# Two stacked blocks mixing recurrence, differential, sparse, chunked and cross attention

A Trainium2 kernel in Tile, and a series of changes to it. Each change is traced through the code, then its result is given.

The kernel keeps the residual in eight SBUF tiles `h`, runs two layers of a first block, then two layers of a second block whose token mixer is driven step by step from `STEPS2`. Weights arrive by DMA on the sync queue, and weights and activations are split into a high and a low F32R part, so that `mm3` forms a product from three matmuls accumulated in one PSUM bank. ScalarE and VectorE evacuate and split the results, GpSimd does side sums and memsets, and `attend` with `turn` forms a softmax tile and transposes it through PSUM. In the second block's mixer, `bank` sends every second `tr` request to the single `bc` bank, and a background generator interleaves the top-k rounds with other steps. All ordering comes from the framework's tracking of tile accesses and from the number of slots each tag has.

## The inputs

The reference program's inputs, by name, type and shape:

~~~text
x: float32 [1, 512, 1024]
meta_tokens: float32 [16, 1024]
norm_mix_g: float32 [2, 1024]
w_in: float32 [2, 1024, 2560]
q_norm_g: float32 [2, 64]
k_norm_g: float32 [2, 64]
lambda_q1: float32 [2, 64]
lambda_k1: float32 [2, 64]
lambda_q2: float32 [2, 64]
lambda_k2: float32 [2, 64]
subln_g: float32 [2, 128]
conv_w: float32 [2, 4, 512]
conv_b: float32 [2, 512]
w_rg: float32 [2, 8, 64, 64]
b_rg: float32 [2, 512]
w_ig: float32 [2, 8, 64, 64]
b_ig: float32 [2, 512]
lru_L: float32 [2, 512]
rec_norm_g: float32 [2, 512]
w_out: float32 [2, 1024, 1024]
norm_ffn_g: float32 [2, 1024]
w_gu: float32 [2, 1024, 5632]
w_down: float32 [2, 2816, 1024]
mem_2: float32 [1, 256, 1024]
positions_2: int32 [1, 512]
w_in_2: float32 [2, 1024, 2728]
conv_w_2: float32 [2, 3, 256]
rel_bias_2: float32 [2, 6, 192]
w_mix_out_2: float32 [2, 1024, 1024]
ln1_g_2: float32 [2, 1024]
ln1_b_2: float32 [2, 1024]
w_mq_2: float32 [2, 1024, 1024]
w_mkv_2: float32 [2, 1024, 2048]
w_mo_2: float32 [2, 1024, 1024]
ln2_g_2: float32 [2, 1024]
ln2_b_2: float32 [2, 1024]
w_ff1_2: float32 [2, 1024, 4096]
w_ff2_2: float32 [2, 4096, 1024]
ln3_g_2: float32 [2, 1024]
ln3_b_2: float32 [2, 1024]
~~~

## The kernel

This version passes the check below. Parts that the changes do not touch are left out, as marked.

~~~python
import itertools
import math
from contextlib import ExitStack
import concourse.bass as bass
import concourse.tile as tile
from concourse import mybir
from concourse._compat import with_exitstack
F32 = mybir.dt.float32
F32R = mybir.dt.float32r
BF = mybir.dt.bfloat16
I32 = mybir.dt.int32
AF = mybir.ActivationFunctionType
OP = mybir.AluOpType
AX = mybir.AxisListType
D = 1024
S = 512
NM = 16
T = S + NM
FF1 = 2816
FF2 = 4096
SWAP = [i + 8 if i < 8 else i - 8 if i < 16 else i for i in range(32)]
G_MIX, G_FFN, QG, KG, SUB, CW, CB, BRG, BIG, LRU, RECG, LAM = 0, 8, 16, 17, 18, 19, 35, 39, 43, 47, 51, 55
N_PAR1 = 59
C_ID, C_BLK, C_MASK = 0, 128, 130
C_COS = C_MASK + 240
C_SIN = C_COS + T
C_INV = C_SIN + T
N_CST = C_INV + 4
LN_G, LN_B, CW2 = 0, 24, 48
N_PAR2 = 54
ALPHA = 4.0 ** 0.25
TWO_PI = (6.28125, float.fromhex("0x1.fb4p-10"), 2 * math.pi - 6.28125 - float.fromhex("0x1.fb4p-10"))
SWAP4 = [i + 4 if i < 4 else i - 4 if i < 8 else i for i in range(32)]
RSQRT = (0.7235756368277992, -0.8286977591370136, 0.7162484347877347, -0.6910104446405826)
LOW = -1e30
TAKEN = -3e38
@with_exitstack
def both_blocks(ctx: ExitStack, tc: tile.TileContext, xT, cst, par1, w1in, w1out, w1gu, w1dn, wgate,
                memT, pos, par2, rel, w2in, w2mix, w2mq, w2mkv, w2mo, w2f1, w2f2, out):
    nc = tc.nc
    consts = ctx.enter_context(tc.tile_pool(name="consts", bufs=1))
    wpool = ctx.enter_context(tc.tile_pool(name="w", bufs=1))
    res = ctx.enter_context(tc.tile_pool(name="res", bufs=1))
    psum = ctx.enter_context(tc.tile_pool(name="psum", bufs=1, space=bass.MemoryType.PSUM))
    BANKS = {"mm": 3, "sc": 2, "tr": 1, "av": 1, "bc": 1}
    EXTRA = {"mix1": None, "ff1": None, "mix2": "tr", "cross": "tr", "ff2": None}
    extra, turns = None, {}
    ALL = [(0, 264), (264, 528)]
    REAL = [(16, 528)]
    h = []
    for k in range(8):
        h.append(res.tile([128, T], F32, name=f"h{k}"))
    cs = consts.tile([128, C_COS], F32)
    ct = consts.tile([128, N_CST - C_COS], F32)
    xa = [(res.tile([128, T], F32R, name=f"xh{k}"), res.tile([128, T], F32R, name=f"xl{k}")) for k in range(8)]
    ident = cs[:, C_ID:C_ID + 128]
    blk = cs[:, C_BLK:C_BLK + 2]
    ones = consts.tile([128, 128], F32)
    nc.vector.memset(ones, 1.0 / D)
    one2 = consts.tile([128, 2], F32)
    nc.vector.memset(one2, 1.0)
    ident_b = consts.tile([128, 128], BF)
    mask_b = consts.tile([128, 240], BF)
    cos1, sin1 = ct[:, :T], ct[:, T:2 * T]
    inv = ct[:, 2 * T:]
    def f(ap):
        return ap.bitcast(F32)
    def weight(src, kt=8):
        raw = wpool.tile([128, 8, 128], F32, name="wraw", bufs=3)
        nc.sync.dma_start(raw[:, :kt], src)
        hi = wpool.tile([128, 8, 128], F32R, name="whi", bufs=3)
        nc.scalar.copy(hi[:, :kt], raw[:, :kt])
        lo = wpool.tile([128, 8, 128], F32R, name="wlo", bufs=3)
        nc.vector.tensor_sub(lo[:, :kt], raw[:, :kt], f(hi[:, :kt]))
        return hi, lo
    def mm3(ps, wh, wl, xh, xl, first, last):
        nc.tensor.matmul(ps, wh, xh, start=first, stop=False)
        nc.tensor.matmul(ps, wh, xl, start=False, stop=False)
        nc.tensor.matmul(ps, wl, xh, start=False, stop=last)
    def bank(name):
        n = turns[name] = turns.get(name, 0) + 1
        if name == extra and n % (BANKS[name] + 1) == 0:
            name = "bc"
        return psum.tile([128, 512], F32, name=name, bufs=BANKS[name])
    def share(part):
        nonlocal extra
        extra = EXTRA[part]
    def proj(w, xs, spans):
        got = []
        for a, b in spans:
            ps = bank("mm")
            for k, (xh, xl) in enumerate(xs):
                mm3(ps[:, :b - a], w[0][:, k], w[1][:, k], xh[:, a:b], xl[:, a:b], k == 0, k == len(xs) - 1)
            got.append((ps[:, :b - a], a, b))
        return got
    def split(hi, lo, x):
        nc.scalar.copy(hi, x)
        nc.vector.tensor_sub(lo, x, f(hi))
    def pieces(p, hi, lo, scale):
        nc.scalar.activation(hi, p, AF.Copy, scale=scale)
        nc.vector.scalar_tensor_tensor(lo, p, scale, f(hi), op0=OP.mult, op1=OP.subtract)
    def rsqrt(pool, v, rows, n):
        y = pool.tile([128, 16], F32, name="nwy", bufs=3)
        t = pool.tile([128, 16], F32, name="nwt", bufs=3)
        v, y, t = v[:rows, :n], y[:rows, :n], t[:rows, :n]
        nc.vector.tensor_scalar(y.bitcast(I32), v.bitcast(I32), -0.5, 1597463007.0, op0=OP.mult, op1=OP.add)
        u = pool.tile([128, 16], F32, name="nwu", bufs=3)[:rows, :n]
# ... lines 108 to 115 left out
    def rnorm(pool, xs, a, b, rhs, n, eps):
        c = rhs.shape[1]
        ch = 88 if (b - a) % 88 == 0 else 128
        J = (b - a) // ch
        ps = bank("av")
        for j in range(J):
            for e, x in enumerate(xs):
                nc.tensor.matmul(ps[:ch, 2 * j:2 * j + 2], x[:, a + ch * j:a + ch * j + ch], rhs[:, :2], start=e == 0,
                                 stop=e == len(xs) - 1)
        v = pool.tile([128, 16], F32, name="nwv", bufs=3)
        nc.vector.tensor_scalar(v[:ch, :2 * J], ps[:ch, :2 * J], 1.0 / n, eps, op0=OP.mult, op1=OP.add)
        y = rsqrt(pool, v, ch, 2 * J)
        got = []
        per = J if J * ch <= 512 else J // 2
        if rhs is blk:
            rep = pool.tile([128, 12, 64], F32, name="nrep", bufs=1)
            nc.scalar.copy(rep[:ch, :2 * J], y[:, :, None].to_broadcast([ch, 2 * J, 64]))
        for j0 in range(0, J, per):
            ps = bank("bc")
            for j in range(j0, j0 + per):
                src = rep[:ch, 2 * j:2 * j + 2].rearrange("p a b -> p (a b)") if rhs is blk else \
                    y[:, 2 * j:2 * j + 1].to_broadcast([ch, 128])
                nc.tensor.transpose(ps[:, ch * (j - j0):ch * (j - j0 + 1)], src, ident[:ch, :ch])
            got.append((ps[:, :ch * per], a + ch * j0, a + ch * (j0 + per)))
        return got
    def sumsq(pool, tiles, a, b):
        acc = pool.tile([128, T], F32, name="ss_acc", bufs=1)
        sq = pool.tile([128, T], F32, name="ss_sq", bufs=1)
        for i, t in enumerate(tiles):
            o = sq if i else acc
            nc.gpsimd.tensor_mul(o[:, a:b], t[:, a:b], t[:, a:b])
            if i:
                nc.gpsimd.tensor_add(acc[:, a:b], acc[:, a:b], sq[:, a:b])
        return [acc]
    WOUT = ((0, 1, 2, 3, 4, 5, 6, 7),)
    BYDVE = ("d3", "A20", "d1", "A21")
    PAIRS, HEAD = 4, (4, 2, 3)
    TOPK = (1, 2, 3)
    STEPS2 = ('H', 'I', 'i1', 'i2', 'i3', 'Q1', 'Q0', 'Q2', 'C0', 'd0', 'A00', 'C1', 'A01', 'p', 'A10', 'A11', 'C2', 'v0', 'd2', 'v1', 'p', 'p', 'd3', 'A20', 'd1', 'A21')
    STEPS1 = ("q01", "a0", "q2", "a1", "g01", "q3", "a2", "g2", "a3", "g3")
    QROWS = [(0, 16)] + [(16 + 128 * i, 144 + 128 * i) for i in range(4)]
    KEYS = [128, 256, 384, 512, 528]
    for l in range(2):
        share("mix1")
        lam_init = 0.8 - 0.6 * math.exp(-0.3 * l)
        late = REAL if l == 1 else ALL
        l0 = late[0][0]
        with ExitStack() as lay:
            small = lay.enter_context(tc.tile_pool(name="small", bufs=1))
            par = small.tile([128, N_PAR1], F32)
            nc.sync.dma_start(par, par1[l])
            def col(c):
                return par[:, c:c + 1]
            def prep(gain, a, b):
                for k in range(8):
                    hi, lo = xa[k]
                    nc.scalar.activation(hi[:, a:b], h[k][:, a:b], AF.Copy, scale=col(gain + k))
                    nc.vector.scalar_tensor_tensor(lo[:, a:b], h[k][:, a:b], col(gain + k), f(hi[:, a:b]),
                                                   op0=OP.mult, op1=OP.subtract)
# ... lines 175 to 183 left out
            if l == 0:
                with tc.tile_pool(name="first", bufs=1) as fp:
                    acc = fp.tile([128, T], F32)
                    for k in range(8):
                        sq = fp.tile([128, T], F32, name="sq", bufs=3)
                        nc.scalar.activation(sq if k else acc, h[k], AF.Square)
                        if k:
                            nc.vector.tensor_add(acc, acc, sq)
                    rows = rnorm(small, [acc], 0, T, one2, D, 1e-6)
            else:
                rows = rnorm(small, sumsq(small, h, 0, T), 0, T, one2, D, 1e-6)
            rbc = small.tile([128, T], F32, name="rbc", bufs=1)
            for p, a, b in rows:
                nc.scalar.copy(rbc[:, a:b], p)
            lt = small.tile([128, 8], F32)
# ... lines 199 to 201 left out
            nc.tensor.matmul(ps[:, :2], ones, lt[:, 0:2], start=True, stop=True)
            nc.scalar.activation(lt[:, 2:4], ps[:, :2], AF.Exp, scale=float(D))
            nc.vector.tensor_sub(lt[:, 4:5], lt[:, 3:4], lt[:, 2:3])
            nc.vector.tensor_scalar(lt[:, 5:6], lt[:, 4:5], -lam_init, None, op0=OP.add)
            neglam = lt[:, 5:6]
            gs = small.tile([128, 10], F32)
# ... lines 208 to 210 left out
            lc = small.tile([128, 9, 4], F32)
            L = par[:, LRU:LRU + 4]
            nc.scalar.activation(lc[:, 0], L, AF.Abs)
            nc.scalar.activation(lc[:, 1], lc[:, 0], AF.Exp, scale=-1.0)
            nc.vector.tensor_scalar(lc[:, 2], lc[:, 1], 2.0, None, op0=OP.add)
            nc.vector.reciprocal(lc[:, 2], lc[:, 2])
# ... lines 217 to 227 left out
            with ExitStack() as mixer:
                actb = mixer.enter_context(tc.tile_pool(name="actb", bufs=1))
                at = mixer.enter_context(tc.tile_pool(name="at", bufs=1))
                with ExitStack() as recs:
                    rec = recs.enter_context(tc.tile_pool(name="rec", bufs=1, side="right"))
                    wg = wpool.tile([128, 8, 128], F32, name="wraw", bufs=3)
                    nc.sync.dma_start(wg, wgate[l])
                    wgh = rec.tile([128, 8, 128], F32R)
                    wgl = rec.tile([128, 8, 128], F32R)
# ... lines 237 to 240 left out
                    for i in range(4):
                        w = weight(w1in[l, 12 + i]) if i or w0 is None else w0
                        xr = rec.tile([128, T + 3], F32, name="xr", bufs=1)
# ... lines 244 to 246 left out
                        xc = rec.tile([128, T], F32, name="xc", bufs=1)
# ... lines 248 to 251 left out
                        xch = rec.tile([128, T], F32R, name="xch", bufs=1)
                        xcl = rec.tile([128, T], F32R, name="xcl", bufs=1)
                        split(xch, xcl, xc)
                        rg = rec.tile([128, T], F32, name="rg", bufs=1)
                        ig = rec.tile([128, T], F32, name="ig", bufs=1)
# ... lines 257 to 264 left out
                        d = rec.tile([128, T], F32, name="d", bufs=1)
# ... lines 266 to 274 left out
                        hh = at.tile([128, T], F32, name=f"hh{i}", bufs=1)
# ... lines 276 to 278 left out
                odd = odds.enter_context(tc.tile_pool(name="odd", bufs=1, side="right"))
                heads, mix = {}, [None] * 8
                def qkv(hd):
                    pool = at if hd % 2 == 0 else odd
                    qs = pool.tile([128, 2, T], F32R, name="qs", bufs=1)
                    k1 = pool.tile([128, 2, T], F32R, name="k1", bufs=1)
                    k2 = pool.tile([128, 2, T], F32R, name="k2", bufs=1)
                    for m, gain, spans in ((4 + hd, col(KG), ALL), (hd, gs[:, 0:1], late)):
                        w = weight(w1in[l, m])
                        raw = at.tile([128, T], F32, name="raw", bufs=3)
                        sq = at.tile([128, T], F32, name="sq", bufs=1)
# ... lines 290 to 299 left out
                        hi = at.tile([128, T], F32R, name="nh", bufs=1)
                        lo = at.tile([128, T], F32R, name="nl", bufs=1)
# ... lines 302 to 311 left out
                    raw = at.tile([128, T], F32, name="raw", bufs=3)
                    for p, a, b in proj(w, xa, ALL):
                        nc.vector.tensor_mul(raw[:, a:b], p, rbc[:, a:b])
                    vh = pool.tile([128, 5, 128], F32R, name="vh", bufs=1)
                    vl = pool.tile([128, 5, 128], F32R, name="vl", bufs=1)
# ... lines 317 to 327 left out
                def attend1(hd):
                    qs, k1, k2, vh, vl = heads[hd]
                    oT = at.tile([128, T], F32, name="oT", bufs=1)
                    sq = at.tile([128, T], F32, name="osq", bufs=1)
                    for grp in range(2):
# ... lines 333 to 335 left out
                        ath = at.tile([128, 5, 272], F32R, name="ath", bufs=1)
                        atl = at.tile([128, 5, 272], F32R, name="atl", bufs=1)
# ... lines 338 to 340 left out
                        for i in tiles:
# ... lines 342 to 346 left out
                            st = at.tile([128, 12], F32, name="st", bufs=3)
                            for c in range(2):
                                p = at.tile([128, T], F32, name="p", bufs=3)
# ... lines 350 to 397 left out
                    hi = actb.tile([128, T], F32R, name=f"bh{hd}")
                    lo = actb.tile([128, T], F32R, name=f"bl{hd}")
                    split(hi[:, l0:], lo[:, l0:], oT[:, l0:])
                    mix[hd] = hi, lo
                def gate(hd):
                    w = weight(w1in[l, 16 + hd])
                    gt = at.tile([128, T], F32, name="raw", bufs=3)
                    for p, a, b in proj(w, xa, late):
                        nc.vector.tensor_mul(gt[:, a:b], p, rbc[:, a:b])
                    nc.scalar.activation(gt[:, l0:], gt[:, l0:], AF.Gelu_apprx_tanh)
                    nc.vector.tensor_mul(hs[hd][:, l0:], hs[hd][:, l0:], gt[:, l0:])
                def recout():
                    rows = rnorm(small, sumsq(small, hs, l0, T), l0, T, one2, 512, 1e-6)
                    t2 = [at.tile([128, 2, T], F32R, name=n, bufs=1) for n in ("qs", "k1", "k2")]
                    t1 = [at.tile([128, 5, 128], F32R, name=n, bufs=1).rearrange("p a b -> p (a b)") for n in ("vh", "vl")]
                    spare = [t[:, e] for t in t2 for e in range(2)] + t1
                    for i in range(4):
                        for p, a, b in rows:
                            nc.vector.scalar_tensor_tensor(hs[i][:, a:b], hs[i][:, a:b], col(RECG + i), p, op0=OP.mult, op1=OP.mult)
                        hi, lo = spare[2 * i], spare[2 * i + 1]
                        split(hi[:, l0:T], lo[:, l0:T], hs[i][:, l0:])
                        mix[4 + i] = hi, lo
                def w_out(ks):
                    for m in range(8):
                        w = weight(w1out[l, m])
                        for a, b in late:
                            ps = bank("mm")
                            for k in ks:
                                mm3(ps[:, :b - a], w[0][:, k], w[1][:, k], mix[k][0][:, a:b], mix[k][1][:, a:b], k == ks[0],
                                    k == ks[-1])
                            nc.vector.tensor_add(h[m][:, a:b], h[m][:, a:b], ps[:, :b - a])
# ... lines 429 to 435 left out
            with ExitStack() as ffn:
                share("ff1")
                ff = ffn.enter_context(tc.tile_pool(name="ff", bufs=1))
                prep(G_FFN, l0, T)
                r2 = small.tile([128, T], F32, name="rbc", bufs=1)
# ... lines 441 to 443 left out
                for nf in (8, 7, 7):
                    ys = []
                    for i in range(nf):
                        wg_ = weight(w1gu[l, 2 * (f0 + i)])
                        sg = ff.tile([128, T], F32, name="sg", bufs=3)
# ... lines 449 to 452 left out
                        su = ff.tile([128, T], F32, name="su", bufs=3)
# ... lines 454 to 456 left out
                        hi = ff.tile([128, T], F32R, name=f"yh{i}")
                        lo = ff.tile([128, T], F32R, name=f"yl{i}")
# ... lines 459 to 465 left out
    FULL = [(0, S)]
    HALF = [(0, 256), (256, 512)]
    QT = [(128 * i, 128 * i + 128) for i in range(4)]
    x2 = [(hi[:, :S], lo[:, :S]) for hi, lo in xa]
    def X(k, a, b):
        return h[k][:, NM + a:NM + b]
    def products(ms, spans, w, xs, evac, after=None):
        ws = {}
        for sp in spans:
            for m in ms:
                if m not in ws:
                    ws[m] = weight(w(m))
                for p, a, b in proj(ws[m], xs, [sp]):
                    evac(m, p, a, b)
            if after:
                after(*sp)
    def phase(nm, w, xs, evac, head=0, tail=0, after=None):
        products(range(head), HALF, w, xs, evac)
        for m in range(head, nm - tail):
            products([m], FULL, w, xs, evac)
        products(range(nm - tail, nm), HALF, w, xs, evac, after)
    with ExitStack() as blk2:
        sm = blk2.enter_context(tc.tile_pool(name="sm", bufs=1))
        tabs = []
        with tc.tile_pool(name="tab", bufs=1) as tb:
            halfpi = tb.tile([128, 1], F32)
            nc.vector.memset(halfpi, math.pi / 2)
            pi = tb.tile([128, S], I32)
            nc.sync.dma_start(pi, bass.AP(tensor=pos.tensor, offset=pos.offset, ap=[[0, 128], [1, S]]))
            pf = tb.tile([128, S], F32)
            nc.vector.tensor_copy(pf, pi)
            for n in range(2):
                ang = tb.tile([128, S], F32, name="ang")
                tn = tb.tile([128, S], F32, name="tn")
                if n:
                    co = sm.tile([128, S], F32, name="co")
                    si = sm.tile([128, S], F32, name="si")
                else:
                    co, si = cos1[:, :S], sin1[:, :S]
                nc.vector.tensor_scalar(ang, pf, inv[:, 2 * n:2 * n + 1], None, op0=OP.mult)
# ... lines 506 to 512 left out
                nc.scalar.activation(ang, ang, AF.Abs)
                nc.scalar.activation(co, ang, AF.Sin, bias=halfpi, scale=-1.0)
                tabs.append((co, si))
        def parts(pool, name, shape=None, **kw):
            return (pool.tile(shape or [128, S], F32R, name=name + "h", **kw),
                    pool.tile(shape or [128, S], F32R, name=name + "l", **kw))
        def rope(p, a, b, tab, swap):
            co, si = tab
            t = sm.tile([128, S], F32, name="rt", bufs=1)
            u = sm.tile([128, S], F32, name="ru", bufs=1)
            nc.vector.stream_shuffle(t[:, a:b], p, swap)
            nc.vector.tensor_mul(u[:, a:b], p, co[:, a:b])
            nc.gpsimd.tensor_mul(t[:, a:b], t[:, a:b], si[:, a:b])
            nc.vector.tensor_add(u[:, a:b], u[:, a:b], t[:, a:b])
            return u[:, a:b]
        class Norm:
            def __init__(self, pool, g, b, xs, store=False):
                self.pool, self.g, self.b, self.xs, self.store = pool, g, b, xs, store
                self.acc = pool.tile([128, S], F32, name="acc")
            def add(self, m, p, a, b, first=True, last=True):
                if first:
                    nc.vector.scalar_tensor_tensor(X(m, a, b), X(m, a, b), ALPHA, p, op0=OP.mult, op1=OP.add)
                else:
                    nc.vector.tensor_add(X(m, a, b), X(m, a, b), p)
                if last:
                    if m == 0:
                        nc.gpsimd.tensor_copy(self.acc[:, a:b], X(m, a, b))
                    else:
                        nc.gpsimd.tensor_add(self.acc[:, a:b], self.acc[:, a:b], X(m, a, b))
            def finish(self, a, b):
# ... lines 543 to 546 left out
                for k in range(8):
                    nc.vector.tensor_sub(X(k, a, b), X(k, a, b), mu)
                    sq = self.pool.tile([128, 256], F32, name=f"nsq{k}")
                    nc.scalar.activation(sq, X(k, a, b), AF.Square)
                    if k % 2 and k < 2 * PAIRS:
                        nc.gpsimd.tensor_add(sq, sq, pairs.pop())
                    pairs.append(sq)
# ... lines 554 to 563 left out
                    nc.scalar.activation(X(k, a, b), X(k, a, b), AF.Identity, bias=par[:, self.b + k:self.b + k + 1])
                    if self.store:
                        nc.sync.dma_start(out[k][:, a:b], X(k, a, b))
        for a, b in HALF:
            for k in range(8):
                split(x2[k][0][:, a:b], x2[k][1][:, a:b], X(k, a, b))
        for l in range(2):
            par = sm.tile([128, N_PAR2], F32, name="par2", bufs=2)
            nc.sync.dma_start(par, par2[l])
            share("mix2")
            keep = ExitStack()
            mixp = keep.enter_context(tc.tile_pool(name="mixp", bufs=1, side="right"))
            mixb = parts(mixp, "mb", [128, 6, S])
            mix = [None, None] + [(mixb[0][:, k], mixb[1][:, k]) for k in range(6)]
            with ExitStack() as mixer:
                mx = mixer.enter_context(tc.tile_pool(name="mx", bufs=1))
                dq = mx.tile([128, 6, S], F32R, name="dq")
                dk = parts(mx, "dk")
                dvv = parts(mx, "dvv", [128, 4, 128])
                iw = mx.tile([128, 4, 8], F32, name="iw")
                sc = [mx.tile([128, QT[i][1]], F32, name=f"isc{i}") for i in range(4)]
# ... lines 585 to 587 left out
                idx = idxs.enter_context(tc.tile_pool(name="idx", bufs=1, side="right"))
                iq = idx.tile([128, 8, S], F32R, name="iq")
                ik = idx.tile([128, S], F32R, name="ik")
                nat, chk, ch = {}, {}, None
                def win(m):
                    return w2in[l, m]
                def natural():
                    return parts(mx, "n", bufs=1)
                def transposed(raw, n):
                    ps = bank("tr")
                    for j in range(4):
                        nc.tensor.transpose(ps[:, 128 * j:128 * j + n], raw[:n, QT[j][0]:QT[j][1]], ident[:n, :n])
                    return ps.rearrange("p (j c) -> p j c", j=4)
                def attend(ps, nk, bias, dst):
                    st = mx.tile([128, 4], F32, name="st", bufs=4)
                    p = mx.tile([128, S + 2], F32, name="p", bufs=2)
                    nc.vector.tensor_tensor_reduce(p[:, :nk], ps[:, :nk], bias, scale=-1.0, scalar=3.4e38, op0=OP.add,
                                                   op1=OP.min, accum_out=st[:, 0:1])
                    nc.scalar.activation(p[:, :nk], p[:, :nk], AF.Exp, bias=st[:, 0:1], scale=-1.0, accum_out=st[:, 1:2])
                    nc.vector.reciprocal(st[:, 2:3], st[:, 1:2])
                    if now in BYDVE:
                        nc.vector.tensor_scalar(p[:, :nk], p[:, :nk], st[:, 2:3], None, op0=OP.mult)
                    else:
                        nc.scalar.activation(p[:, :nk], p[:, :nk], AF.Copy, scale=st[:, 2:3])
                    turn(p, nk, dst)
                def turn(p, nk, dst):
                    ps = bank("tr")
                    for j in range(nk // 128):
                        nc.tensor.transpose(ps[:, 128 * j:128 * j + 128], p[:, 128 * j:128 * j + 128], ident)
                    split(dst[0], dst[1], ps[:, :nk].rearrange("p (j c) -> p j c", c=128))
                def scores(q, k1, k2, n):
                    ps = bank("sc")
                    n = max(n, 256)
                    nc.tensor.matmul(ps[:, :n], q, k1[:, :n], start=True, stop=False)
                    nc.tensor.matmul(ps[:, :n], q, k2[:, :n], start=False, stop=True)
                    return ps
                def index_in(m, p, a, b):
                    hi, lo = natural()
                    split(hi, lo, rope(p, a, b, tabs[1], SWAP4))
                    for e in range(4):
                        for o, t in ((0, hi), (32, lo), (64, hi), (96, lo)):
                            nc.sync.dma_start(f(iq[o:o + 32, 4 * m + e]), f(t[32 * e:32 * e + 32]))
                def head_in(m, p, a, b):
# ... lines 631 to 638 left out
                    elif m == 4:
                        split(dk[0][:, a:b], dk[1][:, a:b], rope(p, a, b, tabs[0], SWAP))
                    else:
                        if a == 0:
                            nat[1] = mx.tile([128, S], F32, name="bt", bufs=1)
                        raw = nat[1]
                        nc.scalar.copy(raw[:72, a:b], p[:72])
                        if b == S:
                            p3 = transposed(raw, 72)
                            for o in (0, 64):
                                split(dvv[0][:, :, o:o + 64], dvv[1][:, :, o:o + 64], p3[:, :, :64])
                            nc.vector.tensor_scalar(iw, p3[:, :, 64:72], 8.0 ** -0.5, None, op0=OP.mult)
                def H():
                    products(HEAD, HALF, win, x2, head_in)
                def I():
                    products((0, 1), FULL, win, x2, index_in)
                def indexer(i):
                    q0, q1 = QT[i]
                    for hd in range(8):
                        ps = bank("sc")
                        nc.tensor.matmul(ps[:, :q1], iq[:, hd, q0:q1], ik[:, :q1], start=True, stop=True)
                        rl = mx.tile([128, S + 2], F32, name="p", bufs=2)
                        nc.scalar.activation(rl[:, :q1], ps[:, :q1], AF.Relu)
                        if hd:
                            nc.vector.scalar_tensor_tensor(sc[i][:, :q1], rl[:, :q1], iw[:, i, hd:hd + 1], sc[i][:, :q1],
                                                           op0=OP.mult, op1=OP.add)
                        else:
                            nc.vector.tensor_scalar(sc[i][:, :q1], rl[:, :q1], iw[:, i, 0:1], None, op0=OP.mult)
                    nc.gpsimd.memset(sc[i][:64, q1 - 64:q1], LOW)
                def topk(i):
                    n = QT[i][1]
                    for r in range(16):
                        m8 = mx.tile([128, 8], F32, name="m8", bufs=4)
                        nc.vector.max(m8, sc[i][:, :n])
                        nc.vector.match_replace(sc[i][:, :n], m8, sc[i][:, :n], TAKEN)
                        if r % 4 == 3:
                            yield
                    nc.vector.tensor_scalar(sc[i][:, :n], sc[i][:, :n], TAKEN / 2, LOW, op0=OP.is_gt, op1=OP.mult)
                    ready.add(i)
                    yield
                ready = {0}
                bg = itertools.chain(*(topk(i) for i in TOPK))
                def stack(dst, hi, lo):
                    for e in range(2):
                        nc.sync.dma_start(f(dst[e][:64]), f(hi[64 * e:64 * e + 64]))
                        nc.sync.dma_start(f(dst[e][64:]), f(lo[64 * e:64 * e + 64]))
                def Q(k):
                    w = weight(win(5 + k))
                    for p, a, b in proj(w, x2, FULL):
                        hi, lo = natural()
                        pieces(rope(p, a, b, tabs[0], SWAP), hi, lo, 0.125)
                        stack([dq[:, 2 * k], dq[:, 2 * k + 1]], hi, lo)
                def dsa(i):
                    while i not in ready:
                        next(bg)
                    q0, q1 = QT[i]
                    for par_ in range(2):
                        r = slice(64 * par_, 64 * par_ + 64)
                        aT = parts(mx, "da", [128, 4, 3, 128])
                        for n in range(3):
                            ps = scores(dq[:, 2 * n + par_, q0:q1], dk[0], dk[1], q1)
                            attend(ps, q1, sc[i][:, :q1], (aT[0][:, :i + 1, n], aT[1][:, :i + 1, n]))
                        ps = bank("av")
                        for j in range(i + 1):
                            mm3(ps[:, :384], dvv[0][:, j], dvv[1][:, j], aT[0][:, j], aT[1][:, j], j == 0, j == i)
                        p3 = ps[r, :384].rearrange("p (n c) -> p n c", n=3)
                        split(mixb[0][r, 0:3, q0:q1], mixb[1][r, 0:3, q0:q1], p3)
                def open_ch():
                    idxs.close()
                    return keep.enter_context(tc.tile_pool(name="ch", bufs=1, side="right"))
                def C(pr):
                    ks = [[ch.tile([128, S], F32R, name=n, bufs=3) for n in ("ck1", "ck2", "cq")] for e in range(2)]
                    w = weight(win(8 + 3 * pr))
                    for p, a, b in proj(w, x2, FULL):
                        hi, lo = natural()
                        split(hi, lo, p)
                        stack([ks[0][0], ks[1][0]], hi, hi)
                        stack([ks[0][1], ks[1][1]], lo, lo)
                    w = weight(win(9 + 3 * pr))
                    for p, a, b in proj(w, x2, FULL):
                        hi, lo = natural()
                        pieces(p, hi, lo, 0.125)
                        stack([ks[0][2], ks[1][2]], hi, lo)
                    w = weight(win(10 + 3 * pr))
                    raw = sm.tile([128, S], F32, name="rt", bufs=1)
                    for p, a, b in proj(w, x2, FULL):
                        nc.scalar.copy(raw, p)
                    cv = parts(mx, "cv", [128, 4, 128], bufs=2)
                    split(cv[0], cv[1], transposed(raw, 128))
                    chk[pr] = ks, cv
                def A(pr, e):
                    ks, cv = chk[pr]
                    k1, k2, q = ks[e]
                    r = slice(64 * e, 64 * e + 64)
                    bt = mx.tile([128, S], F32, name="bt", bufs=1)
                    nc.sync.dma_start(bt, rel[l, 2 * pr + e])
                    nc.gpsimd.memset(bt[:64, S - 64:], LOW)
                    for g in range(2):
                        aT = parts(mx, "ca", [128, 4, 256], bufs=1)
                        kts = 2 * g + 2
                        for t in aT:
                            nc.gpsimd.memset(f(t[:, kts - 1, 0:128]), 0.0)
                        for z in range(2):
                            i = 2 * g + z
                            q0, q1 = QT[i]
                            ps = scores(q[:, q0:q1], k1, k2, q1)
                            attend(ps, q1, bt[:, S - q1:], [t[:, :i + 1, 128 * z:128 * z + 128] for t in aT])
                            next(bg, None)
                        ps = bank("av")
                        for j in range(kts):
                            mm3(ps[:, :256], cv[0][:, j], cv[1][:, j], aT[0][:, j], aT[1][:, j], j == 0, j == kts - 1)
                        o = slice(256 * g, 256 * g + 256)
                        split(mixb[0][r, 3 + pr, o], mixb[1][r, 3 + pr, o], ps[r, :256])
                def conv(n):
                    u = mx.tile([128, S + 2], F32, name="p", bufs=2)
                    y = sm.tile([128, S], F32, name="rt", bufs=1)
                    nc.gpsimd.memset(u[:, :2], 0.0)
                    w = weight(win(17 + 3 * n))
                    for p, a, b in proj(w, x2, FULL):
                        nc.scalar.copy(u[:, 2:], p)
                    w = weight(win(18 + 3 * n))
                    for p, a, b in proj(w, x2, FULL):
                        nc.vector.tensor_mul(u[:, 2:], u[:, 2:], p)
                    nc.vector.tensor_scalar(y, u[:, 0:S], par[:, CW2 + n:CW2 + n + 1], None, op0=OP.mult)
# ... lines 763 to 765 left out
                    w = weight(win(19 + 3 * n))
                    for p, a, b in proj(w, x2, FULL):
                        nc.vector.tensor_mul(y, y, p)
                    mix[n] = [ch.tile([128, S], F32R, name=t, bufs=3) for t in (("ck1", "ck2") if n else ("cq", "ck2"))]
                    split(mix[n][0], mix[n][1], y)
                run = {"H": H, "I": I, "i": indexer, "Q": Q, "d": dsa, "C": C, "A": A, "v": conv,
                       "p": lambda: next(bg, None)}
                for now in STEPS2:
                    if now[0] in "CAv" and ch is None:
                        ch = open_ch()
                    run[now[0]](*(int(c) for c in now[1:]))
            share("cross")
            cross = ExitStack()
            kvp = cross.enter_context(tc.tile_pool(name="kvp", bufs=1))
            mems = ExitStack()
            mp = mems.enter_context(tc.tile_pool(name="mp", bufs=1))
            ln = Norm(mp, LN_G, LN_B, x2)
            phase(8, lambda m: w2mix[l, m], mix, ln.add, tail=2, after=ln.finish)
            mem = [parts(mp, f"mem{k}", [128, 256]) for k in range(8)]
            for k in range(8):
                mr = kvp.tile([128, 256], F32, name="mr", bufs=2)
                nc.sync.dma_start(mr, memT[k])
                split(mem[k][0], mem[k][1], mr)
            mk = [parts(kvp, f"mk{k}", [128, 256]) for k in range(8)]
            mv = parts(kvp, "mv", [128, 2, D])
            for m in range(8):
                w = weight(w2mkv[l, m])
                for p, a, b in proj(w, mem, [(0, 256)]):
                    split(mk[m][0], mk[m][1], p)
            for c in range(4):
                pss = [bank("mm")[:, :256] for _ in range(2)]
# ... lines 797 to 803 left out
                for j, ps in enumerate(pss):
                    o = slice(256 * c, 256 * c + 256)
                    split(mv[0][:, j, o], mv[1][:, j, o], ps)
            mems.close()
            keep.close()
            with cross:
                cr = cross.enter_context(tc.tile_pool(name="cr", bufs=1))
                mop = cross.enter_context(tc.tile_pool(name="mop", bufs=1, side="right"))
                mo = [parts(mop, f"mo{k}") for k in range(8)]
                def heads(m, p, a, b):
                    if m % 2 == 0 and a == 0:
                        qs[m] = parts(cr, "mq0", bufs=2)
                        qs[m + 1] = parts(cr, "mq1", bufs=2)
                    pieces(p, qs[m][0][:, a:b], qs[m][1][:, a:b], 1.0 / 16)
                    if m % 2 and b == S:
                        head_(m // 2)
                def head_(hd):
                    aT = parts(cr, "ma", [128, 2, S])
                    for i in range(4):
                        q0, q1 = QT[i]
# ... lines 824 to 827 left out
                        st = cr.tile([128, 4], F32, name="st", bufs=4)
                        p = cr.tile([128, 256], F32, name="p", bufs=3)
                        nc.vector.tensor_reduce(st[:, 0:1], ps[:, :256], axis=AX.X, op=OP.max, negate=True)
                        nc.scalar.activation(p, ps[:, :256], AF.Exp, bias=st[:, 0:1], accum_out=st[:, 1:2])
                        nc.vector.reciprocal(st[:, 2:3], st[:, 1:2])
                        nc.vector.tensor_scalar(p, p, st[:, 2:3], None, op0=OP.mult)
                        turn(p, 256, [t[:, :, q0:q1] for t in aT])
                    for e in range(2):
                        ps = bank("av")
                        o = slice(256 * hd + 128 * e, 256 * hd + 128 * e + 128)
                        for j in range(2):
                            mm3(ps, mv[0][:, j, o], mv[1][:, j, o], aT[0][:, j], aT[1][:, j], j == 0, j == 1)
                        split(mo[2 * hd + e][0], mo[2 * hd + e][1], ps)
                qs = {}
                phase(8, lambda m: w2mq[l, m], x2, heads, head=2)
                ln = Norm(mop, LN_G + 8, LN_B + 8, x2)
                phase(8, lambda m: w2mo[l, m], mo, ln.add, tail=3, after=ln.finish)
            with ExitStack() as ffn:
                share("ff2")
                ff = ffn.enter_context(tc.tile_pool(name="ff", bufs=1))
                ln = Norm(ff, LN_G + 16, LN_B + 16, x2 if l == 0 else None, l == 1)
                for part in range(4):
                    ys = [parts(ff, f"y{i}") for i in range(8)]
                    def up(m, p, a, b):
                        r = ff.tile([128, S], F32, name="r", bufs=3)
                        nc.scalar.activation(r[:, a:b], p, AF.Relu)
                        nc.gpsimd.tensor_mul(r[:, a:b], r[:, a:b], r[:, a:b])
                        split(ys[m][0][:, a:b], ys[m][1][:, a:b], r[:, a:b])
# ... lines 856 to 859 left out
def _tiles(w):
    import numpy as np
    L, K, N = w.shape
    return np.ascontiguousarray(w.reshape(L, K // 128, 128, N // 128, 128).transpose(0, 3, 2, 1, 4))
def _values(w):
    import numpy as np
    L, K, N = w.shape
    return np.ascontiguousarray(w.reshape(L, 2, 4, 128, N // 256, 256).transpose(0, 4, 1, 3, 2, 5)).reshape(L, N // 128, 128, 8, 128)
def _cols(v, n):
    L = v.shape[0]
    return v.reshape(L, n, 128).transpose(0, 2, 1)
def _second_in(w):
    import numpy as np
    offs = np.cumsum((0, 256, 256, 256, 384, 64, 64, 256, 32, 8, 384, 384, 384))
    cb, cc, ch, dq, dk, dv, iq, ik, iw, cq, ck, cv = (w[:, :, a:b] for a, b in zip(offs[:-1], offs[1:]))
    got = [iq, ik, ik, ik, ik, dv, iw, np.zeros((2, D, 56), w.dtype), dk, dk, dq]
    for p in range(3):
        got += [t[:, :, 128 * p:128 * p + 128] for t in (ck, cq, cv)]
    for p in range(2):
        got += [t[:, :, 128 * p:128 * p + 128] for t in (cc, ch, cb)]
    return np.concatenate(got, 2)
def kernel(**inputs):
# ... lines 882 to 943 left out
    for name, a in arrays.items():
        args.append(nc.dram_tensor(name, a.shape, mybir.dt.from_np(a.dtype), kind="ExternalInput").ap())
    args.append(nc.dram_tensor("out_0_dram", (8, 128, S), F32, kind="ExternalOutput").ap())
# ... lines 947 to 952 left out
~~~

## The check

Each version is built for the chip and then run in the instruction-level simulator with its race detector on. The run must end, and the outputs must be finite and agree with the reference within bounds. A version can fail by a data race (a PSUM bank conflict among them), a semaphore race, a deadlock, NaN or inf, wrong values, a read of memory that it has not written, or a refusal by the build. The simulator fills memory that was never written with NaN and refuses most reads of bytes that still belong to an earlier tile. Tile gives a tile its slot at its first write; tiles of one tag take their slots in the order in which the code first writes them, while other ready work may be reordered; a deadlock over slots is found when the kernel is built.

## Change 1, to the kernel above

~~~diff
--- before.py
+++ after.py
@@ -148,7 +148,6 @@
                 nc.gpsimd.tensor_add(acc[:, a:b], acc[:, a:b], sq[:, a:b])
         return [acc]
     WOUT = ((0, 1, 2, 3, 4, 5, 6, 7),)
-    BYDVE = ("d3", "A20", "d1", "A21")
     PAIRS, HEAD = 4, (4, 2, 3)
     TOPK = (1, 2, 3)
     STEPS2 = ('H', 'I', 'i1', 'i2', 'i3', 'Q1', 'Q0', 'Q2', 'C0', 'd0', 'A00', 'C1', 'A01', 'p', 'A10', 'A11', 'C2', 'v0', 'd2', 'v1', 'p', 'p', 'd3', 'A20', 'd1', 'A21')
@@ -605,10 +604,7 @@
                                                    op1=OP.min, accum_out=st[:, 0:1])
                     nc.scalar.activation(p[:, :nk], p[:, :nk], AF.Exp, bias=st[:, 0:1], scale=-1.0, accum_out=st[:, 1:2])
                     nc.vector.reciprocal(st[:, 2:3], st[:, 1:2])
-                    if now in BYDVE:
-                        nc.vector.tensor_scalar(p[:, :nk], p[:, :nk], st[:, 2:3], None, op0=OP.mult)
-                    else:
-                        nc.scalar.activation(p[:, :nk], p[:, :nk], AF.Copy, scale=st[:, 2:3])
+                    nc.scalar.activation(p[:, :nk], p[:, :nk], AF.Copy, scale=st[:, 2:3])
                     turn(p, nk, dst)
                 def turn(p, nk, dst):
                     ps = bank("tr")
@@ -770,10 +766,10 @@
                     split(mix[n][0], mix[n][1], y)
                 run = {"H": H, "I": I, "i": indexer, "Q": Q, "d": dsa, "C": C, "A": A, "v": conv,
                        "p": lambda: next(bg, None)}
-                for now in STEPS2:
-                    if now[0] in "CAv" and ch is None:
+                for step in STEPS2:
+                    if step[0] in "CAv" and ch is None:
                         ch = open_ch()
-                    run[now[0]](*(int(c) for c in now[1:]))
+                    run[step[0]](*(int(c) for c in step[1:]))
             share("cross")
             cross = ExitStack()
             kvp = cross.enter_context(tc.tile_pool(name="kvp", bufs=1))
~~~

The change removes BYDVE and its VectorE branch, so attend always scales p by st[:, 2:3] with nc.scalar.activation, and it renames the STEPS2 loop variable from now to step. Two things are to be checked: whether no code that still runs reads now or BYDVE, and whether the in-place scaling of p in attend is ordered after the reciprocal into st and before the transposes in turn.

In the printed code `now` appears in the loop `for now in STEPS2` with its body, and in the test `if now in BYDVE` inside `attend`. `BYDVE` is assigned once and read only by that test. The diff deletes the assignment and the test and turns every use in the loop into `step`. The string 'A20' still yields the arguments 2 and 0, and 'p' still yields none, so no printed line that runs reads a removed name.

Exp on ScalarE writes `p[:, :nk]` and its row sums into `st[:, 1:2]`. The reciprocal on VectorE reads that column and writes `st[:, 2:3]`, which the Copy takes as its scale. Each pair is a tracked read-after-write with a semaphore, so Exp, reciprocal and Copy run in that order although Exp and Copy share an engine. The Copy reads and writes the same element each time.

The transposes in `turn` read `p` on TensorE and wait for the Copy. `tensor_tensor_reduce` is still the first writer of `p` and `st`, so their 2 and 4 slots are claimed in an unchanged order.

Verdict: it passes the check.

Result: the version passed the check.

## Change 2, to the kernel above

~~~diff
--- before.py
+++ after.py
@@ -605,10 +605,7 @@
                                                    op1=OP.min, accum_out=st[:, 0:1])
                     nc.scalar.activation(p[:, :nk], p[:, :nk], AF.Exp, bias=st[:, 0:1], scale=-1.0, accum_out=st[:, 1:2])
                     nc.vector.reciprocal(st[:, 2:3], st[:, 1:2])
-                    if now in BYDVE:
-                        nc.vector.tensor_scalar(p[:, :nk], p[:, :nk], st[:, 2:3], None, op0=OP.mult)
-                    else:
-                        nc.scalar.activation(p[:, :nk], p[:, :nk], AF.Copy, scale=st[:, 2:3])
+                    nc.scalar.activation(p[:, :nk], p[:, :nk], AF.Copy, scale=st[:, 2:3])
                     turn(p, nk, dst)
                 def turn(p, nk, dst):
                     ps = bank("tr")
~~~

The change makes attend scale p by st[:, 2:3] with nc.scalar.activation in every step, and leaves BYDVE and the loop variable now defined. Two things are to be checked: whether the ScalarE copy gives the same p[:, :nk] as the VectorE multiply in the steps that BYDVE lists, and whether that copy is ordered after the reciprocal into st and before the transposes in turn.

`BYDVE` lists two `dsa` steps of 6 `attend` calls each and two `A` steps of 4, which makes 20 calls per layer. Both forms multiply the fp32 tile `p[:, :nk]` by the one-column operand `st[:, 2:3]`. The Trainium skill's page "ScalarE: Activation LUTs" gives ACTIVATE as func(scale * in + bias) in fp32, with a per-partition pointer allowed as scale. Copy without a bias is therefore the row's product with 1/sum, as on VectorE. The names `now` and `BYDVE` stay defined and are merely unused in `attend`.

The reciprocal reads `st[:, 1:2]` from Exp's `accum_out` and writes `st[:, 2:3]`. The Copy reads that column, so a tracked dependency puts it after the reciprocal, and through it after Exp's writes of `p`. `turn` transposes `p` on TensorE and waits for the Copy.

Slots are untouched. The `sc` bank is last read by `tensor_tensor_reduce`, before the changed line, and `tensor_tensor_reduce` still makes the first write of `p` and `st`. 'C1' precedes 'A01', so two `cv` pairs are alive together, and `cv` has two slots.

Verdict: it passes the check.

Result: the version passed the check.

## Change 3, on top of change 1

~~~diff
--- before.py
+++ after.py
@@ -690,7 +690,7 @@
                     q0, q1 = QT[i]
                     for par_ in range(2):
                         r = slice(64 * par_, 64 * par_ + 64)
-                        aT = parts(mx, "da", [128, 4, 3, 128])
+                        aT = [t.rearrange("p (j n c) -> p j n c", j=4, n=3) for t in parts(mx, "aT", [128, 1536], bufs=2)]
                         for n in range(3):
                             ps = scores(dq[:, 2 * n + par_, q0:q1], dk[0], dk[1], q1)
                             attend(ps, q1, sc[i][:, :q1], (aT[0][:, :i + 1, n], aT[1][:, :i + 1, n]))
@@ -719,7 +719,7 @@
                     raw = sm.tile([128, S], F32, name="rt", bufs=1)
                     for p, a, b in proj(w, x2, FULL):
                         nc.scalar.copy(raw, p)
-                    cv = parts(mx, "cv", [128, 4, 128], bufs=2)
+                    cv = parts(mx, "cv", [128, 4, 128], bufs=1)
                     split(cv[0], cv[1], transposed(raw, 128))
                     chk[pr] = ks, cv
                 def A(pr, e):
@@ -730,7 +730,7 @@
                     nc.sync.dma_start(bt, rel[l, 2 * pr + e])
                     nc.gpsimd.memset(bt[:64, S - 64:], LOW)
                     for g in range(2):
-                        aT = parts(mx, "ca", [128, 4, 256], bufs=1)
+                        aT = [t[:, :1024].rearrange("p (j c) -> p j c", j=4) for t in parts(mx, "aT", [128, 1536], bufs=2)]
                         kts = 2 * g + 2
                         for t in aT:
                             nc.gpsimd.memset(f(t[:, kts - 1, 0:128]), 0.0)
~~~

The change gives dsa and A views of one shared pair of aT tags with two slots each, and cuts the cv tiles of C from two slots to one. Two things are to be checked: whether every aT element that mm3 reads was written in that same tile, and whether each C can get its cv slot without waiting on work that itself needs that C to finish.

`dsa` views 1536 columns as 4 x 3 x 128. For tile `i`, `nk` is 128(i + 1), so each of three `turn` calls writes blocks 0 to i of its `n`, and `mm3` reads only `j` from 0 to i. `A` views 1024 columns as 4 x 256: z = 0 writes 2g + 1 blocks of columns 0:128, z = 1 writes 2g + 2 blocks of columns 128:256, and the memset fills block `kts - 1`, columns 0:128. `mm3` reads `kts` = 2g + 2 blocks, all written.

In `STEPS2`, 'C1' stands before 'A01'. The `cv` of C0 is read by 'A00' and 'A01', so its only slot stays taken until the last `mm3` of 'A01'. C1's `transposed` holds a bank until `split` has written `cv`.

`bank` alternates `tr` with `bc`, one bank each, so the first two turns of 'A01' ask for both, C1's among them: `tr` if C1's count is odd. That turn, later in its tag's order, waits for C1's split; the split waits for `cv`; `cv` waits for the `mm3` of 'A01'; the `mm3` waits for that turn. The circle is closed, and the build meets a deadlock.

Verdict: it deadlocks.

Result: the version deadlocked.

~~~text
DeadlockException: Deadlock detected!
Tile aTl_14071 (needed by I-14073, InstMemset from kernel.py::736) is waiting for a slot of tag 'aTl' (without tag= or offset=, a tile's tag is its name) of pool 'mx' (bufs=2); all of that tag's slots are held by aTl_13929, aTl_13982.
Tile aTh_14070 (needed by I-14072, InstMemset from kernel.py::736) is waiting for a slot of tag 'aTh' (without tag= or offset=, a tile's tag is its name) of pool 'mx' (bufs=2); all of that tag's slots are held by aTh_13928, aTh_13981.
Tile cvh_13916 (needed by I-13923, InstTensorCopy from kernel.py::97) is waiting for a slot of tag 'cvh' (without tag= or offset=, a tile's tag is its name) of pool 'mx' (bufs=1); all of that tag's slots are held by cvh_13551.
[cut]
~~~

## Change 4, to the kernel above

~~~diff
--- before.py
+++ after.py
@@ -694,7 +694,7 @@
                     q0, q1 = QT[i]
                     for par_ in range(2):
                         r = slice(64 * par_, 64 * par_ + 64)
-                        aT = parts(mx, "da", [128, 4, 3, 128])
+                        aT = [t.rearrange("p (j n c) -> p j n c", j=4, n=3) for t in parts(mx, "aT", [128, 1536], bufs=2)]
                         for n in range(3):
                             ps = scores(dq[:, 2 * n + par_, q0:q1], dk[0], dk[1], q1)
                             attend(ps, q1, sc[i][:, :q1], (aT[0][:, :i + 1, n], aT[1][:, :i + 1, n]))
@@ -723,7 +723,7 @@
                     raw = sm.tile([128, S], F32, name="rt", bufs=1)
                     for p, a, b in proj(w, x2, FULL):
                         nc.scalar.copy(raw, p)
-                    cv = parts(mx, "cv", [128, 4, 128], bufs=2)
+                    cv = parts(mx, "cv", [128, 4, 128], bufs=1)
                     split(cv[0], cv[1], transposed(raw, 128))
                     chk[pr] = ks, cv
                 def A(pr, e):
@@ -734,7 +734,7 @@
                     nc.sync.dma_start(bt, rel[l, 2 * pr + e])
                     nc.gpsimd.memset(bt[:64, S - 64:], LOW)
                     for g in range(2):
-                        aT = parts(mx, "ca", [128, 4, 256], bufs=1)
+                        aT = [t[:, :1024].rearrange("p (j c) -> p j c", j=4) for t in parts(mx, "aT", [128, 1536], bufs=2)]
                         kts = 2 * g + 2
                         for t in aT:
                             nc.gpsimd.memset(f(t[:, kts - 1, 0:128]), 0.0)
~~~

The change replaces the separate da and ca tiles of dsa and A with views of a two-slot aT pair, and allocates cv in C with bufs=1. Two things are to be checked: whether the order of STEPS2 lets each cv be released before the next C must hold its tr bank for the split, and whether the aT views cover exactly what turn writes and mm3 reads.

`STEPS2` runs 'C0', 'd0', 'A00', 'C1', 'A01'. `chk[0]` hands the `cv` of C0 to `A(0, 0)` and `A(0, 1)`, so the last `mm3` of 'A01' is its final reader. C1 comes earlier: its `transposed` fills a bank, and `split` then needs a `cv` slot, of which there is one, still C0's.

That bank is freed only after both instructions of the split. With `extra` set to "tr", `bank` gives odd counts `tr` and even counts `bc`, each a single bank. The four `turn` calls of 'A01' therefore visit each bank twice, and one of the first two needs C1's bank, which is `tr` for an odd C1 count. Tiles of one tag are written in code order, so 'A01' cannot pass C1. The turn waits for C1's split, the split for `cv`, `cv` for the `mm3` of 'A01', and that `mm3` for the turn.

The views are complete: 4 x 3 x 128 is 1536 and 4 x 256 is 1024, `turn` writes i + 1 blocks, and the memset fills block `kts - 1`, columns 0:128. The circle over `cv` and the transpose bank remains, and the build cannot schedule it.

Verdict: it deadlocks.

Result: the version deadlocked.

~~~text
DeadlockException: Deadlock detected!
Tile aTl_14071 (needed by I-14073, InstMemset from kernel.py::740) is waiting for a slot of tag 'aTl' (without tag= or offset=, a tile's tag is its name) of pool 'mx' (bufs=2); all of that tag's slots are held by aTl_13929, aTl_13982.
Tile aTh_14070 (needed by I-14072, InstMemset from kernel.py::740) is waiting for a slot of tag 'aTh' (without tag= or offset=, a tile's tag is its name) of pool 'mx' (bufs=2); all of that tag's slots are held by aTh_13928, aTh_13981.
Tile cvh_13916 (needed by I-13923, InstTensorCopy from kernel.py::97) is waiting for a slot of tag 'cvh' (without tag= or offset=, a tile's tag is its name) of pool 'mx' (bufs=1); all of that tag's slots are held by cvh_13551.
[cut]
~~~
